# A change to a kernel

A Trainium2 kernel in Tile. Each change is traced through the code before it is run; then its result is given, and at the end why.

## The inputs

From the reference program:

~~~python
D_MODEL = 1024
BATCH = 1
SEQ = 256
DEPTH = 2
CHUNK = 64
LEFT_CHUNKS = 8
BAND = (LEFT_CHUNKS + 1) * CHUNK
HEAD_DIM = 64
N_HEADS_A = 8
N_HEADS_C = 8
WIDTH_A = N_HEADS_A * HEAD_DIM
WIDTH_C = N_HEADS_C * HEAD_DIM
POOL_WINDOWS = (2, 4, 8, 16)
N_POOL_GROUPS = 4
POOL_GROUP_DIM = 128
WIDTH_B = N_POOL_GROUPS * POOL_GROUP_DIM
REL_CLIP = 128
N_REL = 2 * REL_CLIP + 1
N_BRANCHES = 3
D_FF = 2816
Q_BLOCK = 128
N_MOD = 9
EPS = 1e-6
NEG_INF = -1e30
SPLIT_SIZES = (WIDTH_A, WIDTH_A, WIDTH_A, WIDTH_B, WIDTH_C, WIDTH_C, WIDTH_C, N_HEADS_C, N_BRANCHES * D_MODEL)
D_IN = sum(SPLIT_SIZES)
SPLIT_POINTS = tuple(int(p) for p in np.cumsum(SPLIT_SIZES)[:-1])
HEADS_PER_GROUP = 8
DILATION_GROUPS = ((128, 1), (512, 4), (2048, 16))
N_GROUPS = len(DILATION_GROUPS)
N_ATTN_HEADS = N_GROUPS * HEADS_PER_GROUP
QKV_WIDTH = N_ATTN_HEADS * HEAD_DIM
ATTN_OUT = HEADS_PER_GROUP * HEAD_DIM
CONV_WIDTH = D_MODEL
CONV_K = 3
NUM_BUCKETS = 32
MAX_DISTANCE = 2048
BLOCK = 128
def setup_inputs(seed=0):
    out = dict(first_inputs(seed))
    for name, value in second_inputs(seed + 1).items():
        if name != "x":
            out[name + "_2"] = value
    return out
def setup_inputs(seed=0):
    import zlib
    import numpy as np
    out = dict(_drawn_inputs(seed))
    spreads = {}
    factors = {'qk_gain': 7.405, 'pool_scale': 3.37}
    for name, (base, spread) in spreads.items():
        noise = np.random.default_rng([zlib.crc32(name.encode()), seed]).standard_normal(out[name].shape)
        drawn = base * np.exp(spread * noise) if base else spread * noise
        out[name] = __import__('jax').numpy.asarray(drawn.astype(out[name].dtype))
    for name, factor in factors.items():
        out[name] = (out[name] * factor).astype(out[name].dtype)
    return out
~~~

## The kernel

This version passes the check below.

~~~python
from contextlib import ExitStack
import numpy as np
import concourse.bass as bass
import concourse.tile as tile
from concourse import mybir
F32 = mybir.dt.float32
F32R = mybir.dt.float32r
I32 = mybir.dt.int32
AF = mybir.ActivationFunctionType
OP = mybir.AluOpType
AX = mybir.AxisListType
P = 128
D = 1024
KT = D // P
DFF = 2816
W1 = 6664
W2 = 9728
NH = 8
HD = 64
EPS = 1e-6
BIG = 1e30
NEG = -1e30
HL = 11
LAG = 5
RAW = 3
NS = 26
SLOT = 520
NA = 7
MM = 4
TP = 2
AT = 2
PV = 2
AF0 = 14
AE0 = 8
AF1 = 36
AE1 = 6
AF2 = 16
AE2 = 4
WF = 1
NP = 3
YA0 = 4
YA1 = 4
YB0 = 4
YB1 = 4
WA = 1
WS = 0
ST = 1
PB0 = 0x33
PA1 = 0
PB1 = 0x0f
XO = 1
CU = 1
CV = 1
GK = 5
J00 = 0
G00 = 7
J01 = 3
G01 = 4
J10 = 0
G10 = 5
J11 = 0
G11 = 4
J20 = 0
G20 = 4
J21 = 3
G21 = 4
J30 = 0
G30 = 4
J31 = 0
G31 = 4
J40 = 0
G40 = 4
J41 = 3
G41 = 4
JB = 4
WV = 4
VA0 = 3
VA1 = 3
VC0 = 5
VC1 = 4
TA = 0
PV2 = 1
TB = 0
class Program:
    def __init__(self, tc, ctx, ins, out):
        self.tc, self.nc, self.i, self.out = tc, tc.nc, ins, out
        pool = lambda name, bufs, **kw: ctx.enter_context(tc.tile_pool(name=name, bufs=bufs, **kw))
        self.const = pool("const", 1)
        self.rawp = pool("raw", RAW)
        self.hlp = pool("hl", HL)
        self.slots = pool("slots", NS)
        self.attp = pool("att", NA)
        self.modp = pool("mods", 1)
        self.adap = pool("ada", NP)
        self.smallp = pool("small", 40)
        self.mmp = pool("mm", MM, space=bass.MemoryType.PSUM)
        self.tpp = pool("tp", TP, space=bass.MemoryType.PSUM)
        self.atp = pool("atp", AT, space=bass.MemoryType.PSUM)
        self.dram = pool("dram", 1, space=bass.MemoryType.DRAM)
        self.n = 0
        self.units = {}
        self.pos = [0, 0]
        self.mods = {}
        self.guard = None
        self.late = 0
        self.first, self.lastmm = None, [None, None]
        g = globals()
        self.joints = [[(g['J%d%d' % (k, t)], g['G%d%d' % (k, t)], GK) for t in range(2)] for k in range(5)]
    def name(self, s):
        self.n += 1
        return f"{s}{self.n}"
    def S(self, shape, dt=F32, att=False):
        t = (self.attp if att else self.slots).tile([P, SLOT if not att else 512], dt, tag="a" if att else "s", name=self.name("a" if att else "s"))
        n = int(np.prod(shape))
        ap = t[:, :n]
        if len(shape) == 2:
            ap = ap.rearrange("p (a b) -> p a b", a=shape[0])
        elif len(shape) == 3:
            ap = ap.rearrange("p (a b c) -> p a b c", a=shape[0], b=shape[1])
        return ap
    def small(self, n, dt=F32):
        t = self.smallp.tile([P, 8], dt, tag="m", name=self.name("m"))
        return t[:, :n]
    def mm(self):
        return self.mmp.tile([P, 512], F32, tag="mm", name=self.name("mm"))
    def at(self):
        return self.atp.tile([P, 512], F32, tag="at", name=self.name("at"))
    def pv(self):
        return (self.mm, self.tp, self.at)[PV]()
    def tp(self):
        return self.tpp.tile([P, 512], F32, tag="tp", name=self.name("tp"))
    def order(self, ins, first):
        self.tc.add_manual_dep(ins.ins, first.ins.name, mybir.DependencyInfo(
            mybir.DependencyClass.NoSync, mybir.DependencyReason.DATA), reason="order")
    def behind(self, ins):
        if self.guard and self.guard[1] <= self.pos[0] < self.guard[2]:
            self.order(ins, self.guard[0])
    def room(self, key, w, size, n):
        m = size // n
        turn = key % (HL + WA + WS)
        if w.startswith("ffn") and turn < WA + WS:
            for _ in range(n):
                yield self.S([m], F32R, att=turn < WA)
                yield self.S([m], F32R, att=turn < WA)
            return
        hi = self.hlp.tile([P, 2 * SLOT], F32R, tag="hi", name=self.name("hi"))
        lo = self.hlp.tile([P, 2 * SLOT], F32R, tag="lo", name=self.name("lo"))
        for i in range(n):
            yield hi[:, i * m:(i + 1) * m]
            yield lo[:, i * m:(i + 1) * m]
    def half(self, t, spec, a, split=True):
        nc = self.nc
        key = self.pos[t]
        self.pos[t] += 1
        if t == 0:
            w, off, ld, k0, nk, c0, n = spec
            if a == 0:
                raw = self.rawp.tile([P, 4 * SLOT], F32, tag="raw", name=self.name("raw"))
                raw = raw[:, :nk * n].rearrange("p (k n) -> p k n", k=nk)
                src = self.i[w]
                nc.sync.dma_start(raw, bass.AP(tensor=src.tensor, offset=src.offset + off + k0 * P * ld + c0,
                                               ap=[[ld, P], [P * ld, nk], [1, n]]))
                self.raw = raw
            h = nk // 2
            sl = self.raw[:, a * h:(a + 1) * h, :]
            if not split:
                pieces = []
            elif n > SLOT:
                pieces = [sl[:, r, c:c + 512] for r in range(h) for c in range(0, n, 512)]
            elif n > 256:
                pieces = [sl[:, r, :] for r in range(h)]
            else:
                pieces = [sl[:, r:r + 2, :] for r in range(0, h, 2)]
            room = split and self.room(key, w, sum(int(np.prod(q.shape[1:])) for q in pieces), len(pieces))
            hi, lo = [], []
            for i, q in enumerate(pieces):
                u, v = (next(room) for _ in range(2))
                if n <= 256:
                    u, v = (z.rearrange("p (k n) -> p k n", k=2) for z in (u, v))
                nc.scalar.copy(u, q)
                self.behind(nc.vector.tensor_sub(v, q, u.bitcast(F32)))
                hi += [u[:, k, :] for k in range(2)] if n <= 256 else [u]
                lo += [v[:, k, :] for k in range(2)] if n <= 256 else [v]
            if not split:
                hi, lo = [sl[:, r, :] for r in range(h)], [None] * h
            self.units[key] = (spec, a, hi, lo)
        got = self.units[key]
        assert got[0] == spec and got[1] == a
        if t == 1:
            del self.units[key]
        return got[2], got[3]
    def mm3(self, ps, x, wh, wl, start, stop):
        mm = self.nc.tensor.matmul
        if wl is None:
            return mm(ps, x, wh, start=start, stop=stop)
        xh, xl = x
        mm(ps, xh, wh, start=start, stop=False)
        mm(ps, xh, wl, start=False, stop=False)
        return mm(ps, xl, wh, start=False, stop=stop)
    def gemm(self, t, xT, specs, ps, done=0, nk=None, split=True):
        total = nk or sum(s[4] for s in specs)
        for spec in specs:
            n = spec[6]
            for a in range(2):
                yield
                hi, lo = self.half(t, spec, a, split)
                for r in range(spec[4] // 2):
                    self.lastmm[t] = self.mm3(ps[:, :n], xT[done], hi[r], lo[r], done == 0, done == total - 1)
                    done += 1
    def gemm_wide(self, t, xT, w, off, ps2, kts, nk):
        for k in kts:
            spec = (w, off, D, k, 2, 0, D)
            late = []
            for a in range(2):
                yield
                hi, lo = self.half(t, spec, a)
                for j in range(2):
                    args = ps2[j], xT[k + a], hi[j], lo[j], k + a == 0, k + a == nk - 1
                    if ST and j and k + 2 == nk:
                        late.append(args)
                    else:
                        self.lastmm[t] = self.mm3(*args)
            for args in late:
                self.lastmm[t] = self.mm3(*args)
    @staticmethod
    def cols(w, off, ld, c0, n, nk=KT):
        if n <= 256:
            return [(w, off, ld, k, 8, c0, n) for k in range(0, nk, 8)]
        return [(w, off, ld, k, 4, c0, n) for k in range(0, nk, 4)]
    def transposes(self, srcs, att=False):
        p = self.at() if att else self.tp()
        for j, s in enumerate(srcs):
            i = self.nc.tensor.transpose(p[:, j * P:(j + 1) * P], s, self.ident)
            if self.first:
                self.order(i, self.first)
                self.first = None
        return p[:, :len(srcs) * P].rearrange("p (a b) -> p a b", b=P)
    def hilo(self, src, turn=False):
        a = src.shape[1]
        hi = self.S([a, P], F32R)
        lo = self.S([a, P], F32R)
        if turn:
            src = src[:, :, ::-1]
        self.nc.scalar.copy(hi, src)
        self.nc.vector.tensor_sub(lo, src, hi.bitcast(F32))
        return [(hi[:, j, :], lo[:, j, :]) for j in range(a)]
    def hilo_T(self, src, turn=False):
        m = src.shape[1]
        return self.hilo(self.transposes([src[:, j:j + P] for j in range(0, m, P)]), turn)
    def rsqrt(self, ms, n):
        v = self.nc.vector
        y, a = self.small(n), self.small(n)
        v.tensor_scalar(y.bitcast(I32), ms.bitcast(I32), -0.5, float(0x5F3759DF), op0=OP.mult, op1=OP.add)
        if n == 1:
            mh = self.small(n)
            v.tensor_scalar(mh, ms, -0.5, None, op0=OP.mult)
        for _ in range(3):
            if n == 1:
                v.scalar_tensor_tensor(a, y, mh, y, op0=OP.mult, op1=OP.mult)
            else:
                v.tensor_mul(a, y, y)
                v.scalar_tensor_tensor(a, a, -0.5, ms, op0=OP.mult, op1=OP.mult)
            v.scalar_tensor_tensor(y, a, 1.5, y, op0=OP.add, op1=OP.mult)
        return y
    def rstd_x(self, t):
        nc, x = self.nc, self.x[t]
        scr = self.S([512])
        ss = self.small(2)
        for j in range(2):
            nc.scalar.activation(scr, x[:, j * 512:(j + 1) * 512], AF.Square, scale=D ** -0.5, accum_out=ss[:, j:j + 1])
        ms = self.small(1)
        nc.vector.scalar_tensor_tensor(ms, ss[:, 0:1], EPS, ss[:, 1:2], op0=OP.add, op1=OP.add)
        return self.rsqrt(ms, 1)
    def scaled(self, t, r, A, j, cuts=1):
        h = self.S([512])
        m = 512 // cuts
        for k in range(0, 512, m):
            c = slice(j * 512 + k, j * 512 + k + m)
            self.last_norm = self.nc.vector.scalar_tensor_tensor(h[:, k:k + m], self.x[t][:, c], r, A[:, c], op0=OP.mult,
                                                                 op1=OP.mult)
        return h
    def shifted_T(self, h, B, j, whole=False):
        nc = self.nc
        out = []
        full = self.S([4, P]) if whole else None
        p = self.transposes([h[:, k:k + P] for k in range(0, 512, P)])
        hi = self.S([4, P], F32R)
        lo = self.S([4, P], F32R)
        for k in range(4):
            b = B[:, j * 4 + k:j * 4 + k + 1]
            if whole:
                nc.scalar.activation(full[:, k, :], p[:, k, :], AF.Identity, bias=b)
                out.append((hi[:, k, :], lo[:, k, :]))
                continue
            nc.scalar.activation(hi[:, k, :], p[:, k, :], AF.Identity, bias=b)
            nc.vector.scalar_tensor_tensor(lo[:, k, :], p[:, k, :], b, hi.bitcast(F32)[:, k, :],
                                           op0=OP.add, op1=OP.subtract)
            out.append((hi[:, k, :], lo[:, k, :]))
        if whole:
            nc.scalar.copy(hi, full)
            nc.vector.tensor_sub(lo, full, hi.bitcast(F32))
            self.full.append([full[:, k, :] for k in range(4)])
        return out
    def norm(self, t, A, B):
        blk, _, s = self.now[t]
        ahead, first, n = self.joints[0 if s == 0 else s + 2 * blk][t]
        r = self.rstd_x(t)
        hs = [self.scaled(t, r, A, j, (CU, CV)[j]) for j in range(2)]
        self.late = self.late + ahead if t else -ahead
        for _ in range(ahead):
            yield
        self.first = self.lastmm[1 - t] if ahead else None
        out = [pair for j in range(2) for pair in self.shifted_T(hs[j], B, j)]
        self.guard = (self.last_norm, self.pos[0] + first, self.pos[0] + first + n)
        return out
    def hold(self, t):
        wait = (self.late, -self.late)[t]
        if wait > 0:
            self.late = 0
        for _ in range(wait):
            yield
    def residual(self, t, ps2, G):
        nc, x = self.nc, self.x[t]
        for j in range(2):
            c = slice(j * 512, (j + 1) * 512)
            d = self.S([512])
            nc.vector.tensor_mul(d, ps2[j], G[:, c])
            nc.vector.tensor_add(x[:, c], x[:, c], d)
    def ada(self, blk, l, v, j, early=False, direct=0):
        nc = self.nc
        w, b, ca = (("w_ada", "b_ada", self.ca[0]), ("ada_w_2", "ada_b_2", self.ca[1]))[blk]
        w, b = self.i[w], self.i[b]
        ld = 9 * D
        c0 = v * D + j * 512
        part = self.adap.tile([P, 512], F32, tag="part", name=self.name("part"))
        row = bass.AP(tensor=b.tensor, offset=b.offset + l * ld + c0, ap=[[ld, 1], [1, 512]])
        nc.gpsimd.memset(part, 0.0)
        nc.gpsimd.dma_start(part[0:1, :], row)
        rows = None
        kt = 0
        for u in range(4 if early else 2):
            nk = 2 if early else 4
            if early:
                raw = self.hlp.tile([P, 2 * SLOT], F32, tag=("hi", "lo")[u % 2], name=self.name("raw"))
            else:
                raw = self.rawp.tile([P, 4 * SLOT], F32, tag="raw", name=self.name("raw"))
            raw = raw[:, :nk * 512].rearrange("p (k n) -> p k n", k=nk)
            nc.sync.dma_start(raw, bass.AP(tensor=w.tensor, offset=w.offset + (l * D + kt * P) * ld + c0,
                                           ap=[[ld, P], [P * ld, nk], [1, 512]]))
            for k in range(nk):
                if direct >> kt & 1:
                    first = rows is None
                    rows = self.tp() if first else rows
                    nc.tensor.matmul(rows, self.cab[kt // 4][:, kt % 4, :], raw[:, k, :], start=first, stop=False)
                else:
                    self.behind(nc.vector.scalar_tensor_tensor(part, raw[:, k, :], ca[:, kt:kt + 1], part, op0=OP.mult,
                                                               op1=OP.add))
                kt += 1
        hi = self.S([512], F32R)
        lo = self.S([512], F32R)
        nc.scalar.copy(hi, part)
        nc.vector.tensor_sub(lo, part, hi.bitcast(F32))
        first = rows is None
        rows = self.tp() if first else rows
        nc.tensor.matmul(rows, self.ones, hi, start=first, stop=False)
        nc.tensor.matmul(rows, self.ones, lo, start=False, stop=True)
        return rows
    def mod(self, sub, what, j, early=False, direct=0):
        nc = self.nc
        blk, l, s = sub
        if j == 0:
            self.mods[sub, what] = self.modp.tile([P, KT if what == "B" else D], F32, tag=what, name=self.name(what))
        dst = self.mods[sub, what]
        rows = self.ada(blk, l, 3 * s + {"B": 0, "A": 1, "G": 2}[what], j, early, direct)
        if what == "B":
            self.pick(rows, dst, j)
            return
        dst = dst[:, j * 512:(j + 1) * 512]
        if what == "A":
            g = self.i[("norm_gain", "norm_g_2")[blk]]
            gb = self.S([512])
            nc.gpsimd.dma_start(gb, bass.AP(tensor=g.tensor, offset=g.offset + (l * 3 + s) * D + j * 512,
                                            ap=[[0, P], [1, 512]]))
            nc.vector.scalar_tensor_tensor(dst, rows, 1.0, gb, op0=OP.add, op1=OP.mult)
        else:
            nc.scalar.mul(dst, rows, 0.5)
    def load_x(self, t):
        self.x.append(self.const.tile([P, D], F32, name=f"x{t}"))
        self.nc.sync.dma_start(self.x[t], self.i["x"][0, t * P:(t + 1) * P, :])
        self.r0.append(self.rstd_x(t))
    def pick(self, rows, dst, j):
        scr = self.S([P])
        for k in range(4):
            self.nc.vector.tensor_tensor_reduce(scr, rows[:, k * P:(k + 1) * P], self.ident, scale=1.0, scalar=0.0, op0=OP.mult,
                                                op1=OP.add, accum_out=dst[:, j * 4 + k:j * 4 + k + 1])
    def begin(self, t, j):
        sub, m = self.subs[0], self.mods
        if t == 0:
            if j == 0:
                self.x, self.r0 = [], []
                self.mod(sub, "A", j)
                self.load_x(0)
                if XO == 0:
                    self.load_x(1)
                self.mod(sub, "B", j, False, PB0)
                if XO:
                    self.load_x(1)
            else:
                self.mod(sub, "A", j, True, PA1)
                self.mod(sub, "B", j, True, PB1)
            hs = [self.scaled(u, self.r0[u], m[sub, "A"], j) for u in range(2)]
            self.h0[j] = [self.shifted_T(h, m[sub, "B"], j, WF and j == 0) for h in hs]
        return self.h0[j][t]
    def ffn(self, t, sub):
        nc = self.nc
        blk, l, s = sub
        f = 0 if s == 0 else 1
        sfx = ("", "_2")[blk]
        m = self.mods
        begin = sub == self.subs[0]
        if begin:
            hT = self.begin(t, 0)
        else:
            hT = yield from self.norm(t, m[sub, "A"], m[sub, "B"])
        g = []
        gT = {}
        def prep(i):
            n = min(512, DFF - i * 512)
            gT[i] = self.hilo_T(g[i][:, :n])
        off = (l * 2 + f) * D * DFF
        for j in range(6):
            n = min(512, DFF - j * 512)
            gate, up = (self.cols(w + sfx, off, DFF, j * 512, n) for w in ("ffn_w_gate", "ffn_w_up"))
            pg = self.mm()
            if j == JB:
                yield from self.hold(t)
            if begin and j == 0:
                pu = self.mm()
                yield from self.gemm(t, self.full[t] if WF else hT, gate[:1], pg, 0, KT, not WF)
                yield from self.gemm(t, self.full[t] if WF else hT, up[:1], pu, 0, KT, not WF)
                hT += self.begin(t, 1)
                yield from self.gemm(t, hT, gate[1:], pg, 4, KT)
            else:
                yield from self.gemm(t, hT, gate, pg)
            gj = self.S([512])
            nc.scalar.activation(gj[:, :n], pg[:, :n], AF.Silu)
            if begin and j == 0:
                yield from self.gemm(t, hT, up[1:], pu, 4, KT)
            else:
                pu = self.mm()
                yield from self.gemm(t, hT, up, pu)
            nc.vector.tensor_mul(gj[:, :n], gj[:, :n], pu[:, :n])
            g.append(gj)
            if j == 4:
                prep(0)
        del hT
        o = [self.mm(), self.mm()]
        off = (l * 2 + f) * DFF * D
        xT = {}
        for i in range(6):
            for kk, pair in enumerate(gT.pop(i)):
                xT[i * 4 + kk] = pair
            if i + 1 < 6:
                prep(i + 1)
            nk = min(4, 22 - i * 4)
            yield from self.gemm_wide(t, xT, "ffn_w_down" + sfx, off, o, range(i * 4, i * 4 + nk, 2), 22)
        self.residual(t, o, m[sub, "G"])
    def heads_T(self, src, scale, turn=False):
        p = self.transposes([src[:, j * P:(j + 1) * P] for j in range(4)])
        o = self.S([4, P])
        self.nc.scalar.mul(o[:, :, ::-1] if turn else o, p, scale)
        return o
    def head_norm_T(self, ps, gain, turn=False):
        nc = self.nc
        sq = self.S([512])
        nc.scalar.activation(sq, ps, AF.Square, scale=HD ** -0.5)
        ss = self.small(NH)
        nc.vector.tensor_reduce(ss, sq.rearrange("p (h e) -> p h e", h=NH), axis=AX.X, op=OP.add)
        nc.vector.tensor_scalar(ss, ss, EPS, None, op0=OP.add)
        r = self.rsqrt(ss, NH)
        n = self.S([512])
        nc.vector.tensor_mul(n.rearrange("p (h e) -> p h e", h=NH), ps.rearrange("p (h e) -> p h e", h=NH),
                             r[:, :, None].to_broadcast([P, NH, HD]))
        return self.heads_T(n, gain, turn)
    def head(self, x, h):
        return x[(h % 2) * HD:(h % 2 + 1) * HD, h // 2, :]
    def along(self, t, main, every):
        for _ in main:
            side = self.side[t]
            if side:
                if side[1] % every == 0:
                    next(side[0], None)
                side[1] += 1
            yield
    def drain(self, t):
        for _ in self.side[t][0]:
            pass
        _, _, out, turn = self.side[t]
        self.side[t] = None
        return self.hilo_T(out, turn)
    def attend(self, t, qT, kT, V, extra, bias, out):
        nc = self.nc
        nk = t + 1
        g = 4 // nk
        for h0 in [a + b for a in range(0, NH, 2 * g) for b in range(2)]:
            ssum = self.small(g)
            nmin = self.small(g)
            heads = range(h0, h0 + 2 * g, 2)
            bank = self.at()[:]
            ps = bank.rearrange("p (h k) -> p h k", h=g)
            pk = bank.rearrange("p (h k c) -> p h k c", h=g, k=nk)
            more = extra(h0, g, pk) if extra else []
            for i, (dst, lhs, rhs) in enumerate(more):
                nc.tensor.matmul(dst, lhs, rhs, start=i == 0, stop=False, skip_group_check=True)
            for hh, h in enumerate(heads):
                for k in range(nk):
                    nc.tensor.matmul(pk[:, hh, k, :], self.head(qT, h), self.head(kT[k], h),
                                     start=not more, stop=True, skip_group_check=True)
            b, e = bias(h0, g)
            for hh in range(g):
                nc.vector.tensor_tensor_reduce(e[:, hh, :], ps[:, hh], b(hh), scale=1.0, scalar=BIG, op0=OP.add,
                                               op1=OP.min, accum_out=nmin[:, hh:hh + 1])
                nc.scalar.activation(e[:, hh, :], e[:, hh, :], AF.Exp, bias=nmin[:, hh:hh + 1], scale=-1.0,
                                     accum_out=ssum[:, hh:hh + 1])
            p = self.transposes([e[:, hh, k * P:(k + 1) * P] for hh in range(g) for k in range(nk)], att=not TB)
            pT = self.S([4, P], att=True)
            nc.scalar.copy(pT, p)
            r = self.small(g)
            nc.vector.reciprocal(r, ssum)
            pv = self.pv()[:, :g * HD].rearrange("p (h e) -> p h e", h=g)
            for hh, h in enumerate(heads):
                for k in range(nk):
                    nc.tensor.matmul(pv[:, hh, :], pT[:, hh * nk + k, :], V[k][:, h * HD:(h + 1) * HD],
                                     start=k == 0, stop=k == nk - 1, skip_group_check=True)
            nc.vector.tensor_mul(out.rearrange("p (h e) -> p h e", h=NH)[:, h0:h0 + 2 * g - 1:2, :], pv,
                                 r[:, :, None].to_broadcast([P, g, HD]))
            yield
    def toeplitz(self, tab, row0, rows, off, n, nrow, dst):
        self.nc.gpsimd.dma_start(dst, bass.AP(tensor=tab.tensor, offset=tab.offset + row0 * 384 + off,
                                              ap=[[1, P], [rows * 384, nrow], [1, n]]))
    def evac(self, ps, n=512):
        o = self.S([n])
        self.nc.scalar.copy(o, ps[:, :n])
        return o
    def gate(self, ps):
        e = self.S([512])
        self.nc.scalar.activation(e, ps, AF.Tanh, scale=0.5)
        return e
    def mixer1(self, t, sub):
        nc = self.nc
        _, l, s = sub
        m, sh = self.mods, self.shared
        off = l * D * W1
        hT = yield from self.norm(t, m[sub, "A"], m[sub, "B"])
        cols = lambda c0, n=512: self.cols("w_in", off, W1, c0, n)
        if t == 0:
            sh.clear()
            qg = self.small(4)
            for a in range(2):
                src = self.i["qk_gain"]
                nc.gpsimd.dma_start(qg[a * HD:(a + 1) * HD, :],
                                    bass.AP(tensor=src.tensor, offset=src.offset + l * HD * 4, ap=[[4, HD], [1, 4]]))
            qs = self.small(4)
            nc.vector.tensor_scalar(qs, qg, -(HD ** -0.5), None, op0=OP.mult)
            fb = self.small(8)
            src = self.i["forget_bias"]
            nc.gpsimd.dma_start(fb, bass.AP(tensor=src.tensor, offset=src.offset + l * NH, ap=[[0, P], [1, NH]]))
            pc = self.small(4)
            nc.gpsimd.dma_start(pc, self.i["pool_scale"][l])
            sh.update(qg=qg, qs=qs, fb=fb, pc=pc)
        qg, qs = sh["qg"], sh["qs"]
        ps = {}
        def proj(name, c0, n=512):
            ps[name] = self.mm()
            yield from self.gemm(t, hT, cols(c0, n), ps[name])
        yield from proj("q", 0)
        qT = self.head_norm_T(ps.pop("q"), qs[:, 0:1], True)
        yield from proj("k", 512)
        sh["kA", t] = self.head_norm_T(ps.pop("k"), qg[:, 1:2])
        yield from self.hold(t)
        yield from proj("v", 1024)
        sh["vA", t] = self.evac(ps.pop("v"))
        def bias(h0, g):
            d = self.S([g, (t + 1) * P], att=True)
            self.toeplitz(self.tab1[l], h0, 2, (1 - t) * P, (t + 1) * P, g, d)
            nc.gpsimd.memset(d[HD:, :, t * P + HD:], BIG)
            return (lambda hh: d[:, hh, :]), d
        ends = range(t + 1)
        out = self.S([512])
        self.side[t] = [self.attend(t, qT, [sh["kA", k] for k in ends], [sh["vA", k] for k in ends], None, bias, out), 0, out,
                        True]
        along = lambda main: self.along(t, main, (VA0, VA1)[t])
        yield from along(proj("q", 2048))
        qT = self.head_norm_T(ps.pop("q"), qs[:, 2:3])
        yield from along(proj("k", 2560))
        sh["kC", t] = self.head_norm_T(ps.pop("k"), qg[:, 3:4])
        pa, pb = self.mm(), self.mm()
        def wide():
            done = 0
            for spec in [("w_in", off, W1, k, 4, 3072, 520) for k in (0, 4)]:
                for a in range(2):
                    yield
                    hi, lo = self.half(t, spec, a)
                    for r in range(2):
                        for c, bank in ((0, pa), (260, pb)):
                            self.mm3(bank[:, :260], hT[done], hi[r][:, c:c + 260], lo[r][:, c:c + 260], done == 0, done == 7)
                        done += 1
        yield from along(wide())
        vC = sh["vC", t] = self.S([512])
        nc.scalar.copy(vC[:, :260], pa[:, :260])
        nc.scalar.copy(vC[:, 260:], pb[:, :252])
        z, n0, n1, ls = (self.small(8) for _ in range(4))
        v = nc.vector
        v.tensor_add(z, pb[:, 252:260], sh["fb"])
        v.scalar_tensor_tensor(n0, z, -1.0, z, op0=OP.mult, op1=OP.min)
        nc.scalar.activation(n1, n0, AF.Exp)
        nc.scalar.activation(n0, n1, AF.Ln, bias=1.0)
        v.scalar_tensor_tensor(ls, z, 0.0, n0, op0=OP.min, op1=OP.subtract)
        lh, ll = self.small(8, F32R), self.small(8, F32R)
        v.tensor_copy(lh, ls)
        v.tensor_sub(ll, ls, lh.bitcast(F32))
        sh["ls", t] = (lh, ll)
        def spread(part, h0, g, tri):
            o = self.S([g, P], F32R, att=True)
            nc.vector.tensor_mul(o, part.bitcast(F32)[:, h0:h0 + 2 * g - 1:2, None].to_broadcast([P, g, P]),
                                 tri.bitcast(F32)[:, None, :].to_broadcast([P, g, P]))
            return o
        def extra(h0, g, pt):
            more = []
            own = [sh["ls", t][part][:, h0:h0 + 2 * g - 1:2, None] for part in range(2)]
            for o in own:
                if t == 0:
                    more.append((pt[:, :, 0, :], self.mtri, o.to_broadcast([P, g, P])))
                else:
                    more.append((pt, self.mtri, o[:, :, None, :].to_broadcast([P, g, 2, P])))
            for part in range(2):
                more.append((pt[:, :, t, :], self.ones, spread(sh["ls", t][part], h0, g, self.tri)))
                if t == 1:
                    more.append((pt[:, :, 0, :], self.ones, spread(sh["ls", 0][part], h0, g, self.ntri)))
            return more
        def hidden(h0, g):
            c = self.causal2[:, (1 - t) * P:]
            return (lambda hh: c), self.S([g, (t + 1) * P], att=True)
        yA = self.drain(t)
        out = self.S([512])
        self.side[t] = [self.attend(t, qT, [sh["kC", k] for k in ends], [sh["vC", k] for k in ends], extra, hidden, out), 0, out,
                        False]
        along = lambda main: self.along(t, main, (VC0, VC1)[t])
        yield from along(proj("u", 1536))
        sh["u", t] = self.evac(ps.pop("u"))
        d = self.tp()[:].rearrange("p (g c) -> p g c", g=4)
        bands = []
        for b in ((0,), (2, 1))[t]:
            bt = self.S([4, P])
            nc.gpsimd.dma_start(bt, self.i["bands"][b])
            bands.append(bt)
        for g in range(4):
            for k in range(t + 1):
                nc.tensor.matmul(d[:, g, :], sh["u", k][:, g * P:(g + 1) * P], bands[k][:, g, :],
                                 start=k == 0, stop=k == t, skip_group_check=True)
        dT = self.S([4, P])
        nc.vector.tensor_copy(dT, d)
        wp = self.S([4, P])
        src = self.i["w_pool"]
        nc.gpsimd.dma_start(wp, bass.AP(tensor=src.tensor, offset=src.offset + l * 4 * P * P,
                                        ap=[[P, P], [P * P, 4], [1, P]]))
        y = self.tp()[:].rearrange("p (g c) -> p g c", g=4)
        for g in range(4):
            nc.tensor.matmul(y[:, g, :], wp[:, g, :], dT[:, g, :], start=True, stop=True, skip_group_check=True)
        yB = self.S([4, P])
        nc.vector.tensor_mul(yB, y, sh["pc"][:, :, None].to_broadcast([P, 4, P]))
        yB = self.hilo(yB)
        mT = []
        for j in range(2):
            for n in range(3):
                yield from along(proj("g", 3592 + n * D + j * 512))
                e = self.gate(ps.pop("g"))
                if n == 2 and j == 0:
                    yC = self.drain(t)
                pb = self.mm()
                yield from along(self.gemm(t, yC if n == 2 else (yA, yB)[n], self.cols("w_branch", (l * 3 + n) * 512 * D, D, j * 512, 512, nk=4), pb))
                if n == 0:
                    acc = e
                nc.vector.scalar_tensor_tensor(e, e, 1.0, pb, op0=OP.add, op1=OP.mult)
                if n:
                    nc.vector.tensor_add(acc, acc, e)
            mT += self.hilo_T(acc)
        o = [self.mm(), self.mm()]
        yield from self.gemm_wide(t, mT, "w_out", l * D * D, o, range(0, KT, 2), KT)
        self.residual(t, o, m[sub, "G"])
    def mixer2(self, t, sub):
        nc = self.nc
        _, l, s = sub
        m, sh = self.mods, self.shared
        off = l * D * W2
        hT = yield from self.norm(t, m[sub, "A"], m[sub, "B"])
        if t == 0:
            sh.clear()
            cw = self.const.tile([P, 3, KT], F32, tag=f"cw{l}", name=f"cw{l}")
            nc.gpsimd.dma_start(cw, self.i["conv_w_2"][l])
            sh["cw"] = cw
        ps = {}
        def proj(name, c0, n=512):
            ps[name] = self.mm()
            yield from self.gemm(t, hT, self.cols("w_in_2", off, W2, c0, n), ps[name])
        along = lambda main: self.along(t, main, WV)
        out = self.S([512])
        for p in range(2):
            c = p * 2304
            yield from along(proj("q", c))
            q = self.evac(ps.pop("q"))
            q01 = self.heads_T(q, -(HD ** -0.5), True)
            yield from along(proj("k", c + 512))
            k = self.evac(ps.pop("k"))
            k01 = self.heads_T(k, 1.0)
            if p == 0:
                yield from self.hold(t)
            yield from along(proj("z", c + 1024))
            z = self.evac(ps.pop("z"))
            tr = self.transposes([z[:, j * P:(j + 1) * P] for j in range(4)])
            z = self.S([4, P])
            nc.scalar.mul(z[:, :2, ::-1], tr[:, :2], -(HD ** -0.5))
            nc.scalar.copy(z[:, 2:], tr[:, 2:])
            yield from along(proj("v", c + 1536))
            v01 = self.evac(ps.pop("v"))
            yield from along(proj("v", c + 2048, 256))
            v2 = self.evac(ps.pop("v"), 256)
            sh[p, t] = k01, z[:, 2:], v01, v2
            if p:
                for _ in self.side[t][0]:
                    pass
            self.side[t] = [self.attend2(t, p, q01, z[:, :2], out), 0, out, True]
        cw = sh["cw"]
        yC = []
        for j in range(2):
            yield from along(proj("c", 5632 + j * 512))
            u = self.evac(ps.pop("c"))
            yield from along(proj("h", 6656 + j * 512))
            nc.vector.tensor_mul(u, u, ps.pop("h"))
            tr = self.transposes([u[:, k * P:(k + 1) * P] for k in range(4)])
            uT = self.S([4, P + 2])
            nc.scalar.copy(uT[:, :, 2:], tr)
            if t == 0:
                nc.vector.memset(uT[:, :, :2], 0.0)
                halo = self.small(8).rearrange("p (a b) -> p a b", a=4)
                nc.vector.tensor_copy(halo, uT[:, :, P:])
                sh["halo", j] = halo
            else:
                nc.vector.tensor_copy(uT[:, :, :2], sh["halo", j])
            y = self.S([4, P])
            for k in range(4):
                kt = j * 4 + k
                nc.scalar.mul(y[:, k, :], uT[:, k, 2:], cw[:, 2, kt:kt + 1])
                for i in (1, 0):
                    nc.vector.scalar_tensor_tensor(y[:, k, :], uT[:, k, i:i + P], cw[:, i, kt:kt + 1], y[:, k, :],
                                                   op0=OP.mult, op1=OP.add)
            yield from along(proj("b", 4608 + j * 512))
            cb = self.evac(ps.pop("b"))
            nc.vector.tensor_mul(y, y, self.transposes([cb[:, k * P:(k + 1) * P] for k in range(4)]))
            yC += self.hilo(y)
        mT = []
        for j in range(2):
            acc = None
            for c0, w, nkt in ((7680, "w_conv_out_2", 8), (8704, "w_attn_out_2", 4)):
                yield from along(proj("g", c0 + j * 512))
                e = self.gate(ps.pop("g"))
                if j == 0 and nkt == 4:
                    yA = self.drain(t)
                pb = self.mm()
                yield from along(self.gemm(t, yC if nkt == 8 else yA,
                                           self.cols(w, l * nkt * P * D, D, j * 512, 512, nk=nkt), pb))
                nc.vector.scalar_tensor_tensor(e, e, 1.0, pb, op0=OP.add, op1=OP.mult)
                if acc is None:
                    acc = e
                else:
                    nc.vector.tensor_add(acc, acc, e)
            mT += self.hilo_T(acc)
        o = [self.mm(), self.mm()]
        yield from self.gemm_wide(t, mT, "w_o_2", l * D * D, o, range(0, KT, 2), KT)
        self.residual(t, o, m[sub, "G"])
    def attend2(self, t, p, q01, q2, out):
        nc, sh = self.nc, self.shared
        nk = t + 1
        kw = nk * P
        parts = ((0, 3),) if t == 0 else ((0, 2), (2, 3))
        row = lambda x, h, j: x[(h % 2) * HD:(h % 2 + 1) * HD, j + h // 2, :]
        def query(h, g):
            return row(q2, h, 0) if g == 2 else row(q01, h, 2 * g)
        def key(h, g, k):
            k01, k2, _, _ = sh[p, k]
            return row(k2, h, 0) if g == 2 else row(k01, h, 2 * g)
        def value(h, g, k):
            _, _, v01, v2 = sh[p, k]
            return v2[:, h * HD:(h + 1) * HD] if g == 2 else v01[:, g * 256 + h * HD:g * 256 + (h + 1) * HD]
        for h in range(4):
            nmin = self.small(2)
            es = []
            for i, (g0, g1) in enumerate(parts):
                b = self.S([g1 - g0, kw], att=True)
                self.toeplitz(self.tab2, g0 * NH + p * 4 + h, NH, (P, 0)[t], kw, g1 - g0, b)
                s = self.at()[:, :(g1 - g0) * kw].rearrange("p (g c) -> p g c", c=kw)
                for g in range(g0, g1):
                    for k in range(nk):
                        nc.tensor.matmul(s[:, g - g0, k * P:(k + 1) * P], query(h, g), key(h, g, k), start=True, stop=True,
                                         skip_group_check=True)
                nc.vector.tensor_tensor_reduce(b, s, b, scale=1.0, scalar=nmin[:, 0:1] if i else BIG,
                                               op0=OP.add, op1=OP.min, accum_out=nmin[:, i:i + 1])
                es.append(b)
            sums = self.small(2)
            for i, b in enumerate(es):
                nc.scalar.activation(b, b, AF.Exp, bias=nmin[:, t:t + 1], scale=-1.0, accum_out=sums[:, i:i + 1])
            r = self.small(1)
            if t:
                nc.vector.tensor_add(r, sums[:, 0:1], sums[:, 1:2])
                nc.vector.reciprocal(r, r)
            else:
                nc.vector.reciprocal(r, sums[:, 0:1])
            eT = []
            for (g0, g1), b in zip(parts, es):
                m = (g1 - g0) * nk
                bank = self.at()
                for c in range(m):
                    nc.tensor.transpose(bank[:, c * P:(c + 1) * P], b[:, c // nk, (c % nk) * P:(c % nk + 1) * P], self.ident)
                pT = self.S([m, P], att=True)
                nc.scalar.copy(pT, bank[:, :m * P].rearrange("p (a b) -> p a b", b=P))
                eT += [(g0 + c // nk, c % nk, pT[:, c, :]) for c in range(m)]
            pv = bank[:, m * P:m * P + HD]
            for c, (g, k, e) in enumerate(eT):
                nc.tensor.matmul(pv, e, value(h, g, k), start=c == 0, stop=c == 3 * nk - 1, skip_group_check=True)
            nc.vector.tensor_scalar(out[:, (p * 4 + h) * HD:(p * 4 + h + 1) * HD], pv, r, None, op0=OP.mult)
            yield
    def last(self, t):
        nc, x = self.nc, self.x[t]
        r = self.rstd_x(t)
        for j in range(2):
            c = slice(j * 512, (j + 1) * 512)
            o = self.S([512])
            nc.vector.scalar_tensor_tensor(o, x[:, c], r, self.fg[:, c], op0=OP.mult, op1=OP.mult)
            nc.scalar.dma_start(self.out[0, t * P:(t + 1) * P, c], o)
    def stream(self, t):
        for sub in self.subs:
            self.now[t] = sub
            self.count[t] = 0
            if sub[2] != 1:
                yield from self.ffn(t, sub)
            elif sub[0] == 0:
                yield from self.mixer1(t, sub)
            else:
                yield from self.mixer2(t, sub)
        self.last(t)
    def consts(self):
        nc, const = self.nc, self.const
        load = lambda ap, src, eng=nc.gpsimd: eng.dma_start(ap, src)
        self.ca = []
        for blk, name in enumerate(("c", "c_2")):
            c = const.tile([P, KT], F32, name=f"c{blk}")
            load(c, self.i[name], nc.sync)
            nc.scalar.activation(c, c, AF.Silu)
            self.ca.append(c)
        self.ones = const.tile([P, P], F32R, name="ones")
        self.one = const.tile([P, 1], F32, name="one")
        nc.vector.memset(self.one, 1.0)
        nc.vector.tensor_copy(self.ones, self.one[:, 0:1].to_broadcast([P, P]))
        self.ident = const.tile([P, P], F32, name="ident")
        load(self.ident, self.i["ident"], nc.scalar)
        self.cab = [self.S([4, P]) for _ in range(2)]
        for k, c in enumerate(self.cab):
            nc.vector.tensor_copy(c, self.ca[0][:, k * 4:k * 4 + 4, None].to_broadcast([P, 4, P]))
    def table(self, rows, n):
        t = self.dram.tile([n, 384], F32, name=self.name("table"))
        self.nc.gpsimd.dma_start(t[:], rows)
        return t[:]
    def late_consts(self):
        nc, const = self.nc, self.const
        load = lambda ap, src: nc.gpsimd.dma_start(ap, src)
        tri = self.S([P])
        load(tri, self.i["tri"])
        self.tri, self.mtri, self.ntri = (const.tile([P, P], F32R, name=n) for n in ("tri", "mtri", "ntri"))
        nc.vector.tensor_copy(self.tri, tri)
        nc.vector.tensor_scalar(self.mtri, tri, -1.0, None, op0=OP.mult)
        nc.vector.tensor_scalar(self.ntri, tri, -1.0, None, op0=OP.add)
        self.causal2 = const.tile([P, 2 * P], F32, name="causal2")
        load(self.causal2, self.i["causal"])
        self.tab1 = []
        for l in range(2):
            b = self.S([256])
            load(b[:NH], self.i["rel_bias"][l][:, :256])
            e = self.S([384])
            nc.vector.tensor_scalar(e[:NH, :127], b[:NH, 0:1].to_broadcast([NH, 127]), -1.0, None, op0=OP.mult)
            nc.vector.tensor_scalar(e[:NH, 127:383], b[:NH], -1.0, None, op0=OP.mult)
            nc.vector.memset(e[:NH, 383:], 0.0)
            self.tab1.append(self.table(e[:NH], NH))
        rb = self.S([24])
        load(rb[:32], self.i["rel_bias_2"])
        oh = self.S([384])
        load(oh[:32], self.i["onehot"])
        mk = self.S([384])
        load(mk[:24], self.i["masks"])
        p = self.tp()
        nc.tensor.matmul(p[:24, :384], rb[:32], oh[:32], start=True, stop=True)
        nc.vector.tensor_sub(mk[:24], mk[:24], p[:24, :384])
        self.tab2 = self.table(mk[:24], 24)
    def build(self):
        nc = self.nc
        self.subs = [(b, l, s) for b in range(2) for l in range(2) for s in range(3)]
        self.now, self.count, self.shared, self.side = {}, {}, {}, [None, None]
        self.consts()
        self.h0, self.full = {}, []
        gens = [self.stream(0), self.stream(1)]
        jobs = []
        seen = None
        late = False
        step = 0
        alive = True
        while alive:
            if next(gens[0], "end") == "end":
                alive = False
            elif self.now[0] != seen:
                seen = self.now[0]
                start = step
                n = self.subs.index(seen)
                jobs = [(seen, "G", 0), (seen, "G", 1)]
                if n + 1 < len(self.subs):
                    jobs += [(self.subs[n + 1], w, j) for w in "AB" for j in range(2)]
            if step >= LAG:
                next(gens[1])
            if not late and step == 24:
                late = True
                self.late_consts()
            kind = 0 if seen[2] != 1 else 1 + seen[0]
            first, every = ((AF0, AE0), (AF1, AE1), (AF2, AE2))[kind]
            if alive and step - start >= first and (step - start - first) % every == 0 and jobs:
                self.mod(*jobs.pop(0))
            if alive and n + 1 == len(self.subs) and step - start == 50:
                self.fg = self.modp.tile([P, D], F32, tag="A", name="fg")
                g = self.i["final_g_2"]
                nc.gpsimd.dma_start(self.fg, bass.AP(tensor=g.tensor, offset=g.offset, ap=[[0, P], [1, D]]))
            step += 1
        for _ in gens[1]:
            pass
_PLAIN = ["x", "w_ada", "b_ada", "norm_gain", "ffn_w_gate", "ffn_w_up", "ffn_w_down", "w_in", "forget_bias", "w_pool",
          "w_branch", "w_out", "ada_w_2", "ada_b_2", "norm_g_2", "ffn_w_gate_2", "ffn_w_up_2", "ffn_w_down_2",
          "w_in_2", "w_conv_out_2", "w_attn_out_2", "w_o_2", "rel_bias_2", "final_g_2"]
def _constants():
    p = np.arange(P)
    f = np.float32
    out = {"ident": np.eye(P, dtype=f), "tri": (p[:, None] <= p[None, :]).astype(f)}
    causal = np.zeros((P, 2 * P), f)
    causal[:, P:] = np.where(p[None, :] > p[:, None], BIG, 0.0)
    out["causal"] = causal
    bands = np.zeros((3, P, 4, P), f)
    for g, w in enumerate((2, 4, 8, 16)):
        s, t = np.arange(2 * P)[:, None], np.arange(2 * P)[None, :]
        count = np.minimum(t + 1, w).astype(f)
        m = np.where((s <= t) & (s > t - w), f(1) / count, f(0)).astype(f) - (s == t).astype(f)
        bands[0, :, g], bands[1, :, g], bands[2, :, g] = m[:P, :P], m[P:, P:], m[:P, P:]
    out["bands"] = bands
    d = 255 - np.arange(384)
    near = np.maximum(d, 0)
    far = np.maximum(near, 1).astype(f)
    large = 16 + (np.log(far / 16) / np.log(2048 / 16) * 16).astype(np.int32)
    bucket = np.where(near < 16, near, np.minimum(large, 31))
    out["onehot"] = (np.arange(32)[:, None] == bucket[None, :]).astype(f)
    ok = np.stack([(d >= 0) & (d <= w) & (d % r == 0) for w, r in ((128, 1), (512, 4), (2048, 16))])
    out["masks"] = np.repeat(np.where(ok, 0.0, BIG).astype(f), 8, axis=0)
    return out
def kernel(**inputs):
    import concourse.bacc as _bacc
    from concourse.bass_utils import run_bass_kernel_spmd as _run
    a = {k: np.ascontiguousarray(inputs[k]) for k in _PLAIN}
    lay = lambda v: np.ascontiguousarray(v)
    for c in ("c", "c_2"):
        a[c] = lay(np.asarray(inputs[c]).reshape(KT, P).T)
    a["qk_gain"] = lay(np.asarray(inputs["qk_gain"]).transpose(0, 2, 1))
    a["pool_scale"] = lay(np.asarray(inputs["pool_scale"]).reshape(2, 4, P).transpose(0, 2, 1))
    a["conv_w_2"] = lay(np.asarray(inputs["conv_w_2"]).reshape(2, 3, KT, P).transpose(0, 3, 1, 2))
    a["rel_bias"] = lay(np.asarray(inputs["rel_bias"])[:, :, ::-1])
    w = a["w_in_2"]
    qkv = w[..., :4608].reshape(2, D, 9, 2, 256)[:, :, [0, 1, 3, 4, 2, 5, 6, 7, 8]].transpose(0, 1, 3, 2, 4)
    a["w_in_2"] = np.concatenate([qkv.reshape(2, D, 4608), w[..., 4608:]], -1)
    a.update(_constants())
    nc = _bacc.Bacc("TRN2", target_bir_lowering=False, num_devices=1)
    arrays, ins = {}, {}
    for name, v in a.items():
        arrays[f"in_{name}_dram"] = v
        ins[name] = nc.dram_tensor(f"in_{name}_dram", v.shape, mybir.dt.from_np(v.dtype), kind="ExternalInput").ap()
    out = nc.dram_tensor("out_0_dram", (1, 256, D), F32, kind="ExternalOutput").ap()
    with tile.TileContext(nc) as tc, ExitStack() as ctx:
        Program(tc, ctx, ins, out).build()
    r = _run(nc, [arrays], core_ids=[0])
    return r.results[0]["out_0_dram"]
~~~

## The check

Each version is built for the chip and then run in the instruction-level simulator with its race detector on. The run must end, and the outputs must be finite and agree with the reference within bounds. A version can fail by a data race, a semaphore race, a deadlock, NaN or inf, wrong values, a read of memory that it has not written, or a refusal by the build. The simulator fills memory that was never written with NaN and refuses most reads of bytes that still belong to an earlier tile. Tile gives a tile its slot at its first write; tiles of one tag take their slots in the order in which the code first writes them, while other ready work may be reordered; a deadlock over slots is found when the kernel is built.

## Change 1, to the kernel above

~~~diff
--- before.py
+++ after.py
@@ -31,11 +31,11 @@
 AT = 2
 PV = 2
 AF0 = 14
-AE0 = 8
-AF1 = 36
-AE1 = 6
+AE0 = 12
+AF1 = 24
+AE1 = 10
 AF2 = 16
-AE2 = 4
+AE2 = 14
 WF = 1
 NP = 3
 YA0 = 4
@@ -45,9 +45,10 @@
 WA = 1
 WS = 0
 ST = 1
+PA0 = 0
 PB0 = 0x33
 PA1 = 0
-PB1 = 0x0f
+PB1 = 194
 XO = 1
 CU = 1
 CV = 1
@@ -61,7 +62,7 @@
 J11 = 0
 G11 = 4
 J20 = 0
-G20 = 4
+G20 = 6
 J21 = 3
 G21 = 4
 J30 = 0
@@ -71,13 +72,13 @@
 J40 = 0
 G40 = 4
 J41 = 3
-G41 = 4
+G41 = 5
 JB = 4
 WV = 4
 VA0 = 3
-VA1 = 3
+VA1 = 2
 VC0 = 5
-VC1 = 4
+VC1 = 3
 TA = 0
 PV2 = 1
 TB = 0
@@ -267,7 +268,8 @@
         scr = self.S([512])
         ss = self.small(2)
         for j in range(2):
-            nc.scalar.activation(scr, x[:, j * 512:(j + 1) * 512], AF.Square, scale=D ** -0.5, accum_out=ss[:, j:j + 1])
+            self.square = nc.scalar.activation(scr, x[:, j * 512:(j + 1) * 512], AF.Square, scale=D ** -0.5,
+                                               accum_out=ss[:, j:j + 1])
         ms = self.small(1)
         nc.vector.scalar_tensor_tensor(ms, ss[:, 0:1], EPS, ss[:, 1:2], op0=OP.add, op1=OP.add)
         return self.rsqrt(ms, 1)
@@ -289,7 +291,7 @@
         for k in range(4):
             b = B[:, j * 4 + k:j * 4 + k + 1]
             if whole:
-                nc.scalar.activation(full[:, k, :], p[:, k, :], AF.Identity, bias=b)
+                self.order(nc.scalar.activation(full[:, k, :], p[:, k, :], AF.Identity, bias=b), self.square)
                 out.append((hi[:, k, :], lo[:, k, :]))
                 continue
             nc.scalar.activation(hi[:, k, :], p[:, k, :], AF.Identity, bias=b)
@@ -335,7 +337,7 @@
         part = self.adap.tile([P, 512], F32, tag="part", name=self.name("part"))
         row = bass.AP(tensor=b.tensor, offset=b.offset + l * ld + c0, ap=[[ld, 1], [1, 512]])
         nc.gpsimd.memset(part, 0.0)
-        nc.gpsimd.dma_start(part[0:1, :], row)
+        self.row = nc.gpsimd.dma_start(part[0:1, :], row)
         rows = None
         kt = 0
         for u in range(4 if early else 2):
@@ -398,7 +400,7 @@
         if t == 0:
             if j == 0:
                 self.x, self.r0 = [], []
-                self.mod(sub, "A", j)
+                self.mod(sub, "A", j, False, PA0)
                 self.load_x(0)
                 if XO == 0:
                     self.load_x(1)
@@ -697,7 +699,7 @@
         if t == 0:
             sh.clear()
             cw = self.const.tile([P, 3, KT], F32, tag=f"cw{l}", name=f"cw{l}")
-            nc.gpsimd.dma_start(cw, self.i["conv_w_2"][l])
+            self.order(nc.gpsimd.dma_start(cw, self.i["conv_w_2"][l]), self.row)
             sh["cw"] = cw
         ps = {}
         def proj(name, c0, n=512):
@@ -872,7 +874,7 @@
         return t[:]
     def late_consts(self):
         nc, const = self.nc, self.const
-        load = lambda ap, src: nc.gpsimd.dma_start(ap, src)
+        load = lambda ap, src: self.order(nc.gpsimd.dma_start(ap, src), self.row)
         tri = self.S([P])
         load(tri, self.i["tri"])
         self.tri, self.mtri, self.ntri = (const.tile([P, P], F32R, name=n) for n in ("tri", "mtri", "ntri"))
~~~

### Trace

1. The diff in order.
 - AE0 8→12, AF1 36→24, AE1 6→10, AE2 4→14: the steps at which `build` pops modulation jobs. These write `modp` tags "A", "B", "G".
 - PA0=0 is a new name. PB1 0x0f→194 selects which k tiles of the early B job go through the PE, touching `cab` in `slots` and a `tp` bank.
 - G20 4→6 and G41 4→5: the width of the `behind` guard.
 - VA1 3→2 and VC1 4→3: the pace of the side attention for t=1.
 - `self.square` is kept, and the `whole` activation gets an order edge to it.
 - `self.row` is kept. The conv weight load and the loads in `late_consts` get order edges to it.
 - `begin` passes PA0 explicitly.

2. AE0 first. In `build`, a new sub gives `jobs = [(seen, "G", 0), (seen, "G", 1)]` plus four entries for the next sub, in the order A0, A1, B0, B1. One is popped when `step - start >= first and (step - start - first) % every == 0`. With first 14 and every 12 the six offsets are 14, 26, 38, 50, 62, 74. Before the change they were 14, 22, 30, 38, 46, 54. Does stream 0 stay in an ffn long enough to reach offset 74?

3. Count the yields of `ffn` for t=0.
 - `gemm` yields twice per spec.
 - `cols` with n=512 gives k=0 and k=4, so 2 specs and 4 yields. Gate plus up make 8 per j, and 40 for j=0..4.
 - In the first sub, j=0 is cut into `gate[:1]`, `up[:1]`, `gate[1:]`, `up[1:]`, each 2 yields, again 8.
 - At j=5, n=2816-2560=256, so there is one spec with nk=8: 2 yields for gate and 2 for up, 4 in all. Running sum 44.
 - `gemm_wide` yields 2 per pair of k. 22 k tiles are 11 pairs, so 22 yields. Sum 66.
 - `hold` at j==4 adds `self.late` for t=0. In the first sub neither stream runs `norm`, because `begin` is true, so late is its initial 0 and nothing is added.
 The first ffn has 66 yields. `start` is 0, so steps 0 to 65 end inside it, and the call at step 66 enters subs[1].

4. First trips against this: step 14 pops G0, 26 G1, 38 A0, 50 A1, 62 B0. The next would be step 74. At step 66 `next(gens[0])` sets `now[0]` to (0,0,1), then `elif self.now[0] != seen` replaces `jobs` with a fresh list. The leftover `((0,0,1), "B", 1)` is dropped. Does any other line issue it? `mod` is called only in `begin`, for `self.subs[0]`, and in this loop, so nothing does. The old last offset, 54, was below 66, which agrees with the passing version.

5. What B holds. `mod(..., "B", 0)` allocates `self.modp.tile([P, KT ...], tag="B")`, and `pick` writes `dst[:, j * 4 + k]` for k=0..3, so columns 0 to 3. Columns 4 to 7 belong to j=1 and are never written. `modp` has one buffer per tag, so these bytes last held the B tile of subs[0].

6. Who reads them? At step 66 `mixer1` runs `yield from self.norm(t, m[sub, "A"], m[sub, "B"])`. The key exists, so no Python error arises. J10 is 0, so no yields come first. `shifted_T(hs[1], B, 1)` takes `b = B[:, 4+k:5+k]` as the bias of the Identity activation into `hi`, and as the scalar of `scalar_tensor_tensor` into `lo`. Both are reads of columns the new tile never wrote, on every schedule.

7. A middle trip, mixer1, with AF1=24 and AE1=10: offsets 24, 34, 44, 54, 64, 74. Yields: q, k, v, q, k, wide and u are 7×4=28; the gates are 6×(4+2)=36; w_out is 8. Sum 72. `hold` adds no more, since J11 is 0 and late is 0 here. The last offset reached is 71, so B1 of the following ffn is lost too. The old last offset was 36+30=66, within range.

8. Later ffn subs: late is 3 at most, through J01 or J21, so about 69 yields, still below 75. Mixer2: offsets 16 to 86. Yields are 2×(16+2)=36, then 24 for c, h and b, 28 for gates and outputs, and 8 for w_o, sum 96. All six jobs fit there.

9. PB1=194 is 0b11000010: kt 1, 6, 7. At kt=1 `rows is None`, so that matmul carries start=True; kt 6 and 7 use start=False, and the `ones` matmuls close the group. The Trainium skill's PSUM page says the first matmul of a group clears the bits and the rest accumulate, which this follows. `self.cab[1]` now lives until `begin(0, 1)`, one more slot held for a few steps. Live tiles then are 2 `cab`, 6 from the two `shifted_T(whole)` calls and a few scratch, below 26. The vector path covers kt 0 and 2 to 5, so every k is counted once.

10. Order edges. `self.square` is set by `load_x(1)` inside `begin(0, 0)`, before `shifted_T(..., whole)` is traced; both are ScalarE and the edge points backward, so no cycle. `self.row` is set by the first `ada` at step 0, before `late_consts` at step 24 and before mixer2; both ends are issued from gpsimd and the edge points backward. The lambda in `late_consts` now returns None, and no caller uses its value.

11. PA0=0 equals the default `direct=0`. G20 and G41 only lengthen a guard whose target `last_norm` is already traced. VA1 and VC1 advance a generator through `next(side[0], None)`, and `drain` finishes it, so no head is skipped.

12. Weighing: the new order edges, PB1 and the guards close. The lost job is certain and does not depend on timing. Its earliest effect is the first mixer1 reading B columns 4 to 7, bytes never written under that tile and still those of the earlier B tile. The forecast is that the version fails there, as a read of unwritten or stale tile memory, before any value is compared.

Verdict before the run: it reads memory that it has not written, or goes out of bounds (chance of passing: 3 in 100).

### Result

The version read memory that it had not written, or went out of bounds.

~~~text
RuntimeError: Attempt to read data for sbuf tensor B337_1770 (id: 298) accessed memory that's potentially conflicting with
  - B17_151 (line 374, 
~~~

## Trying a fix

Steps 4 to 6 found it: B337 is the second B tile, columns 4 to 7 unwritten, over bytes of B17, the first; the message is cut after "line 374,". Step 7 finds the same slip in mixer1. All six offsets must fit 66 and 72 yields.

~~~diff
--- before.py
+++ after.py
@@ -32,7 +32,7 @@
 PV = 2
 AF0 = 14
-AE0 = 12
-AF1 = 24
-AE1 = 10
+AE0 = 10
+AF1 = 25
+AE1 = 9
 AF2 = 16
 AE2 = 14
~~~

The ffn offsets become 14 to 64, below 66; the mixer1 offsets 25 to 70, below 72; mixer2 already fits. The other edits stay. The new risk is slots: the fourth mixer1 job at 52 meets about 23 live tiles and adds hi and lo, 25 of 26. At 51, by the same count, it would meet 25. The restored B1 jobs run late, with fewer tiles live, so a pass is likely. Chance of passing: 85 in 100.

The patched version passed the check.

The pass confirms that all six jobs now run in each stage that needs them; the patched version was not run on a chip. It cures the fault for both stages, though no run tested the ffn or the mixer1 spacing alone. It gives up the wider spacings 12 and 10, for 10 and 9, and the start at 24, for 25. The live-tile counts stay untested estimates, and the one for step 52 leaves out a tile: the fourth job is an "A" job, so `mod` also takes `gb` from `slots`, beside `hi` and `lo`. `build` still replaces `jobs` without testing that it is empty.

## Why change 1 failed

The code decides this: `jobs` is replaced when stream 0 enters the next sub, so the offset of the last job, `first + 5 * every` in a sub with six jobs, must stay below that sub's yields. `pick` fills four columns per job, and a dropped second job leaves the other four unwritten in a tile that `norm` then reads. Before the change the last offsets, 54 in an ffn and 66 in mixer1, lay below 66 and 72 yields.

A chip would be harmed (not run): by the code, half of the shift would come from another sub's modulation, giving wrong values.

The trace in hindsight. The forecast was right. Steps 3 and 4 decided it, and steps 5 and 6 named the unwritten columns and the earlier owner; these hold. Recounted: mixer1 has 28+36+8=72 yields against offset 74, mixer2 has 96 against 86, and 194 selects kt 1, 6 and 7. Steps 1 and 11 misread the guard: the joint is `(J, G, GK)`, so G20 and G41 move its start, and its width stays at `GK = 5`; the verdict does not rest on that. Step 8 names only J01 and J21, but `J41 = 3` gives the same late of 3 in the ffn after mixer2, so its 69 yields stand. Step 10 names only the first `ada` for `self.row`; each later `ada` sets it again, so the edges in `late_consts` and `mixer2` go to the latest row load traced, which still points backward. The first failure came before the losses in steps 7 and 8 mattered, so the failing run does not test them. The patched version keeps 194, `AE2 = 14`, both guard values and the new order edges, which settles those doubts for the simulator.

To carry over. When a change alters the pace at which queued jobs are popped between yields, compute the last job's offset and compare it with the yields of each stage, and look for the line that replaces the queue while jobs remain.
